# A change to a kernel

A Trainium2 kernel in Tile for eight cores. Each change is traced through the code before it is run; then its result is given, and at the end why.

## The inputs

From the reference program:

~~~python
D_MODEL = 2048
BATCH = 1
SEQ = 256
DEPTH = 1
CHUNK = 64
Q_BLOCK = 128
MIX_WIDTH = D_MODEL
MLA_HEADS = 8
MLA_Q_RANK = 512
MLA_KV_RANK = 256
MLA_NOPE_DIM = 128
MLA_ROPE_DIM = 64
MLA_V_DIM = 128
FOX_HEADS = 8
FOX_HEAD_DIM = 128
D_FF = 5632
MACARON_WEIGHT = 0.5
ROPE_THETA = 10000.0
EPS = 1e-6
N_MOD = 9
FOX_WIDTH = FOX_HEADS * FOX_HEAD_DIM
IN_SIZES = (MLA_Q_RANK, MLA_KV_RANK, MLA_ROPE_DIM, FOX_WIDTH, FOX_WIDTH, FOX_WIDTH, FOX_HEADS)
IN_WIDTH = sum(IN_SIZES)
IN_OFFSETS = tuple(int(v) for v in np.cumsum(IN_SIZES)[:-1])
kernel_name = "hybrid_mla_fox_macaron_adaln_block"
_drawn_inputs = setup_float32
def setup_float32(seed: int = 0) -> dict:
    key = jax.random.key(0)
    ks = jax.random.split(key, 32)
    f32 = jnp.float32
    L, D = DEPTH, D_MODEL
    def w(k, shape, fan_in, mult=1.0):
        return jax.random.normal(k, shape, f32) * (mult * fan_in ** -0.5)
    def gain(k, dim):
        return 1.0 + 0.05 * jax.random.normal(k, (L, dim), f32)
    return {
        "x": jax.random.normal(ks[0], (BATCH, SEQ, D), f32),
        "c": jax.random.normal(ks[1], (BATCH, D), f32),
        "w_ada": w(ks[2], (L, D, N_MOD * D), D, 0.5),
        "b_ada": 0.02 * jax.random.normal(ks[3], (L, N_MOD * D), f32),
        "g_ffn1_pre": gain(ks[4], D),
        "g_ffn1_post": gain(ks[5], D),
        "w1_gate": w(ks[6], (L, D, D_FF), D),
        "w1_up": w(ks[7], (L, D, D_FF), D),
        "w1_down": w(ks[8], (L, D_FF, D), D_FF),
        "g_mix_pre": gain(ks[9], D),
        "g_mix_post": gain(ks[10], D),
        "w_in": w(ks[11], (L, D, IN_WIDTH), D),
        "b_forget": jax.random.uniform(ks[12], (L, FOX_HEADS), f32, 1.0, 4.0),
        "g_q_a": gain(ks[13], MLA_Q_RANK),
        "w_uq": w(ks[14], (L, MLA_Q_RANK, MLA_HEADS * (MLA_NOPE_DIM + MLA_ROPE_DIM)), MLA_Q_RANK),
        "g_kv_a": gain(ks[15], MLA_KV_RANK),
        "w_ukv": w(ks[16], (L, MLA_KV_RANK, MLA_HEADS * (MLA_NOPE_DIM + MLA_V_DIM)), MLA_KV_RANK),
        "w_o": w(ks[17], (L, MIX_WIDTH, D), MIX_WIDTH),
        "g_ffn2_pre": gain(ks[18], D),
        "g_ffn2_post": gain(ks[19], D),
        "w2_gate": w(ks[20], (L, D, D_FF), D),
        "w2_up": w(ks[21], (L, D, D_FF), D),
        "w2_down": w(ks[22], (L, D_FF, D), D_FF),
    }
def setup_float32(seed=0):
    import zlib
    import numpy as np
    out = dict(_drawn_inputs(seed))
    spreads = {}
    factors = {'g_ffn1_pre': 5.306,
     'g_ffn1_post': 6.992,
     'g_mix_pre': 3.447,
     'g_mix_post': 3.882,
     'g_q_a': 8.0,
     'g_kv_a': 6.447,
     'g_ffn2_pre': 5.647,
     'g_ffn2_post': 8.0}
    for name, (base, spread) in spreads.items():
        noise = np.random.default_rng([zlib.crc32(name.encode()), seed]).standard_normal(out[name].shape)
        drawn = base * np.exp(spread * noise) if base else spread * noise
        out[name] = __import__('jax').numpy.asarray(drawn.astype(out[name].dtype))
    for name, factor in factors.items():
        out[name] = (out[name] * factor).astype(out[name].dtype)
    return out
def setup_inputs():
    return {k: jnp.asarray(v).astype(jnp.bfloat16) for k, v in setup_float32(0).items()}
~~~

## The kernel

This version passes the check below.

~~~python
import math
import numpy as np
import ml_dtypes
import concourse.bass as bass
from concourse import mybir
F32 = mybir.dt.float32
BF = mybir.dt.bfloat16
FH = mybir.dt.float16
AF = mybir.ActivationFunctionType
OP = mybir.AluOpType
AX = mybir.AxisListType
P = 128
D = 2048
KD = 16
NF = 6
EPS = 1e-6
AHEAD = 2.35
NEG = -1e30
def input_shard_spec():
    a = ("core_a", "core_b", "hbm")
    spec = {}
    for n in ("w1_gate", "w1_up", "w2_gate", "w2_up"):
        spec[n] = (None, None, a)
    for n in ("w1_down", "w2_down"):
        spec[n] = (None, a, None)
    return spec
def _consts():
    i = np.arange(P)
    ident = np.eye(P)
    chunk = np.where((i[None, :] // 64) <= (i[:, None] // 64), 0.0, NEG)
    causal = np.where(i[None, :] <= i[:, None], 0.0, NEG)
    cb = np.concatenate([ident, chunk, causal], axis=1).astype(ml_dtypes.bfloat16)
    s = -math.sqrt(128.0)
    tri = np.where(i[:, None] <= i[None, :], s, 0.0)
    u = np.concatenate([tri, np.full((P, P), s)], axis=1)
    half = 32
    inv = (np.float32(10000.0) ** (-np.arange(half, dtype=np.float32) / np.float32(half))).astype(np.float32)
    ang = np.arange(256, dtype=np.float32)[:, None] * inv[None, :]
    cos, sin = np.cos(ang).T, np.sin(ang).T
    c64 = np.concatenate([cos, cos], 0)
    s64 = np.concatenate([-sin, sin], 0)
    t2 = np.concatenate([c64, s64], 0)
    cf = t2.astype(np.float32)
    return cb, cf
def _sel():
    e = np.zeros((104, P))
    for i in range(64):
        e[40 + i, i] = 1.0
        e[40 + (i + 32) % 64, 64 + i] = 1.0
    return e.astype(np.float16)
def kernel(tc, ins, outs):
    nc = tc.nc
    out = outs[0]
    G = [list(range(8))]
    cbn, cfn = _consts()
    cb_d = nc.inline_tensor(cbn, name="cb")
    cf_d = nc.inline_tensor(cfn, name="cf")
    import contextlib
    with contextlib.ExitStack() as st:
        sb = st.enter_context(tc.sbuf_pool(name="sb", bufs=1))
        wk = st.enter_context(tc.sbuf_pool(name="wk", bufs=2))
        wad = st.enter_context(tc.sbuf_pool(name="wad", bufs=6))
        w1p = st.enter_context(tc.sbuf_pool(name="w1p", bufs=1))
        pg = st.enter_context(tc.psum_pool(name="pg", bufs=3))
        py = st.enter_context(tc.psum_pool(name="py", bufs=2))
        ps = st.enter_context(tc.psum_pool(name="ps", bufs=3))
        def T(shape, dt, name):
            return sb.tile(shape, dt, name=name, tag=name)
        def W(shape, dt, name):
            return wk.tile(shape, dt, name=name, tag=name)
        def V(shape, dt, name):
            return w1p.tile(shape, dt, name=name, tag=name)
        nc.scalar.preload_act_table_set("natural_log_exp_and_others")
        epst = T([P, 1], F32, "epst")
        nc.vector.memset(epst[:], EPS)
        def rsqrt(o, i, scale):
            nc.scalar.activation(o, i, AF.Ln, bias=epst[:], scale=scale)
            nc.scalar.activation(o, o, AF.Exp, scale=-0.5)
        def silu(e, g, n):
            nc.scalar.activation(e[0:n, :], g, AF.Exp, scale=-1.0)
            nc.scalar.activation(e[0:n, :], e[0:n, :], AF.Ln, bias=1.0)
            nc.scalar.activation(e[0:n, :], e[0:n, :], AF.Exp, scale=-1.0)
            nc.vector.tensor_mul(e[0:n, :], e[0:n, :], g)
        def silu_mul(o, g, u, n):
            e = W([P, P], F32, "sg")
            silu(e, g, n)
            nc.vector.tensor_mul(o, e[0:n, :], u)
        st.enter_context(tc.manual_schedule(engines={mybir.EngineType.PE, mybir.EngineType.SP, mybir.EngineType.DVE, mybir.EngineType.Activation, mybir.EngineType.Pool}))
        yrecv = [[T([P, 8, 256], FH, f"yrecv{i}{a}") for a in range(2)] for i in range(2)]
        hall = [[T([P, 8, 256], FH, f"hall{i}{a}") for a in range(2)] for i in range(2)]
        vsets = [[0, 1], [2], [4, 3], [5], [7, 6], [8]]
        modall = [T([P, 8, len(v) * 2], F32, f"modall{i}") for i, v in enumerate(vsets)]
        latall = [T([104, 8, P], FH, f"latall{a}") for a in range(2)]
        wf = T([P, 8, 16], BF, "wf")
        shared = [t[:] for l in (*yrecv, *hall) for t in l] + [t[:] for t in (*modall[:5], *latall, wf)]
        nsem = 5 + 8 + 4 + 2 + 1
        ccst = st.enter_context(contextlib.ExitStack())
        cc = ccst.enter_context(tc.collective(replica_groups=G, shared_outs=shared, sems=nsem))
        semi = iter(cc.sems)
        def gather(dst, src, pattern):
            s = next(semi)
            i = cc.remote_dma_broadcast_einops(dst, src, remote_sem=s, repeat=pattern)
            cc.wait_inc(s, i, acquire=[dst])
        heavy = []
        mmo = [None]
        gate = [None]
        gates = []
        tiny = []
        def load(dst, src):
            i = nc.sync.dma_start(out=dst, in_=src)
            n = 2 * int(np.prod(dst.shape))
            us = 0.06 + n * max(1.0, 512 / (2 * dst.shape[-1])) / 360e3
            acc = 0.0
            for j, t in reversed(heavy):
                if acc >= AHEAD:
                    tc.add_manual_dep(i.ins, j.ins.name,
                                      mybir.DependencyInfo(mybir.DependencyClass.Sync, mybir.DependencyReason.DATA), reason="window")
                    break
                acc += t
            for gi in gates:
                tc.add_manual_dep(i.ins, gi.name, mybir.DependencyInfo(mybir.DependencyClass.Sync, mybir.DependencyReason.DATA), reason="gate")
            gates.clear()
            heavy.append((i, us))
            if tiny and len(heavy) > 16:
                tiny.pop(0)()
            return i
        cb = T([P, 3 * P], BF, "cb")
        nc.scalar.dma_start(out=cb[:], in_=cb_d[:, :])
        ident = cb[:, 0:P]
        identh_t = T([P, P], FH, "identh")
        nc.vector.tensor_copy(out=identh_t[:], in_=ident)
        identh = identh_t[:]
        chunkm = cb[:, P:2 * P]
        causalm = cb[:, 2 * P:3 * P]
        onesb_t = T([P, P], BF, "onesb")
        nc.vector.memset(onesb_t[:], 1.0)
        onesb = onesb_t[:]
        o256 = T([P, P], BF, "o256")
        nc.vector.memset(o256[:], 1.0 / 256)
        o512 = T([P, P], BF, "o512")
        nc.vector.memset(o512[:], 1.0 / 512)
        onesf_t = T([P, P], F32, "onesf")
        nc.vector.memset(onesf_t[:], 1.0)
        onesf = onesf_t[:]
        par = T([112, P], BF, "par")
        names = ["g_ffn1_pre", "g_ffn1_post", "g_mix_pre", "g_mix_post", "g_ffn2_pre", "g_ffn2_post"]
        nc.scalar.dma_start(out=par[0:16, :], in_=ins["c"][0, :].rearrange("(k p) -> k p", p=P))
        glr = T([8, 104], BF, "glr")
        nc.vector.memset(glr[:], 0.0)
        bown = T([9, 2, P], BF, "bown")
        bv = ins["b_ada"][0, :].rearrange("(j x) -> j x", j=9)
        x_tok = [wk.tile([P, D], BF, name="xtok", tag="big4") for a in range(2)]
        for a in range(2):
            load(x_tok[a][:], ins["x"][0, a * P:(a + 1) * P, :])
        pid = nc.sync.partition_id()
        pidv = nc.vector.partition_id()
        for n, name in enumerate(names):
            nc.gpsimd.dma_start(out=par[16 + n * 16:32 + n * 16, :], in_=ins[name][0, :].rearrange("(k p) -> k p", p=P))
        def load_ada(j):
            tt = []
            for h in range(2):
                t = wad.tile([P, 8, 256], BF, name="wada", tag="wada")
                tt.append(t)
                for e in range(2):
                    r0 = h * 1024 + e * 512
                    src = ins["w_ada"][0, r0:r0 + 512, bass.ds(pid * 256 + j * D, 256)]
                    load(t[:, e * 4:(e + 1) * 4, :], src.rearrange("(k p) c -> p k c", p=P))
            return tt
        nc.sync.dma_start(out=bown[:].rearrange("j c p -> j (c p)"), in_=bv[:, bass.ds(pid * 256, 256)])
        wa = {0: load_ada(0), 1: load_ada(1)}
        wA = T([P, KD, 768], BF, "wA")
        wB = T([P, KD, 640], BF, "wB")
        wd = T([P, 6, D], BF, "wd")
        nc.gpsimd.memset(wd[64:128, 2, :], 0.0)
        hT = [T([P, 6, P], FH, f"hT{a}") for a in range(2)]
        for a in range(2):
            nc.gpsimd.memset(hT[a][64:128, 2, :], 0.0)
        def load_gu(pre, nm, c0, n, t, off, kp):
            src = ins[f"{pre}_{nm}"][0, :, c0:c0 + n].rearrange("(k p) c -> p k c", p=P)
            for k in range(0, KD, kp):
                load(t[:, k:k + kp, off:off + n], src[:, k:k + kp, :])
                yield
        def load_d(pre, g):
            c = slice(g * 512, (g + 1) * 512)
            src = ins[f"{pre}_down"]
            load(wd[:, 0:2, c], src[0, 0:256, c].rearrange("(f p) c -> p f c", p=P))
            load(wd[0:64, 2, c], src[0, 256:320, c])
            load(wd[:, 3:5, c], src[0, 320:576, c].rearrange("(f p) c -> p f c", p=P))
            load(wd[:, 5, c], src[0, 576:704, c])
        def load_ffn(pre, ada=()):
            for _ in ffn_loads(pre, ada):
                pass
        def ffn_loads(pre, ada=()):
            for pt in (("gate", 0, 320, wA, 0, 4), ("up", 0, 256, wB, 0, 4), ("up", 256, 448, wA, 320, 2), ("gate", 320, 384, wB, 256, 2)):
                yield from load_gu(pre, *pt)
            for g in range(4):
                load_d(pre, g)
                yield
            for j in ada:
                wa[j] = load_ada(j)
                yield
        xo = T([32, D], BF, "xo")
        for a in range(2):
            nc.sync.dma_start(out=xo[a * 16:(a + 1) * 16, :], in_=ins["x"][0, bass.ds(pid * 16 + a * P, 16), :])
        wfo = T([P, 2, 8], BF, "wfo")
        bf_ = T([1, 2], BF, "bf_")
        gq, gkv = ins["g_q_a"], ins["g_kv_a"]
        cf = T([P, 2 * P], F32, "cf")
        sel = T([104, P], FH, "sel")
        sel_d = nc.inline_tensor(_sel(), name="seld")
        wfv = ins["w_in"][0, bass.ds(pid * 256, 256), 3904:3912].rearrange("(k p) c -> p k c", p=P)
        for d_, s_ in ((wfo[:], wfv), (bf_[0:1, 0:1], ins["b_forget"][0:1, bass.ds(pid, 1)]),
                       (glr[0:4, :], gq[0, 0:416].rearrange("(s p) -> s p", p=104)), (glr[4:5, 0:96], gq[0:1, 416:512]),
                       (glr[4:5, 96:104], gkv[0:1, 0:8]), (glr[5:7, :], gkv[0, 8:216].rearrange("(s p) -> s p", p=104)),
                       (glr[7:8, 0:40], gkv[0:1, 216:256]), (cf[:], cf_d[:, :]), (sel[:], sel_d[:, :])):
            tiny.append(lambda d_=d_, s_=s_: nc.sync.dma_start(out=d_, in_=s_))
        pT_ps = ps.tile([P, 112], BF, name="pT_ps", tag="ps")
        nc.tensor.transpose(pT_ps[:, 0:16], par[0:16, :], ident[0:16, 0:16])
        cond = T([P, 16], FH, "cond")
        ce = T([P, 16], F32, "ce")
        nc.scalar.activation(ce[:], pT_ps[:, 0:16], AF.Exp, scale=-1.0)
        nc.vector.tensor_scalar(out=ce[:], in0=ce[:], scalar1=1.0, scalar2=None, op0=OP.add)
        nc.vector.reciprocal(out=ce[:], in_=ce[:])
        nc.vector.tensor_mul(cond[:], ce[:], pT_ps[:, 0:16])
        pT2 = ps.tile([P, 112], BF, name="pT2", tag="ps")
        nc.tensor.transpose(pT2[:, :], par[:, :], ident[0:112, 0:112])
        gains = T([P, 6, 16], F32, "gains")
        nc.vector.tensor_copy(out=gains[:].rearrange("p a b -> p (a b)"), in_=pT2[:, 16:112])
        badaT = T([P, 9, 2], F32, "badaT")
        def load_bias():
            bT = ps.tile([P, 2, 10], BF, name="bT", tag="ps")
            for c in range(2):
                nc.tensor.transpose(bT[:, c, 0:9], bown[:, c, :], ident[0:9, 0:9])
            nc.vector.tensor_copy(out=badaT[:].rearrange("p j c -> p c j"), in_=bT[:, :, 0:9])
        rope2 = cf[:, :]
        modown = {}
        def modvec(j):
            i = [i for i, v in enumerate(vsets) if j in v][0]
            if i not in modown:
                modown[i] = W([P, 2 * len(vsets[i])], F32, f"modown{i}")
            n = vsets[i].index(j)
            pm = ps.tile([P, 2], F32, name="pm", tag="ps")
            for c in range(2):
                for k in range(KD):
                    mmo[0] = nc.tensor.matmul(pm[:, c:c + 1], lhsT=wa[j][k // 8][:, k % 8, c * P:(c + 1) * P],
                                     rhs=cond[:, k:k + 1], start=(k == 0), stop=(k == KD - 1))
            if j == 0:
                load_bias()
            nc.vector.tensor_add(modown[i][:, 2 * n:2 * n + 2], pm[:], badaT[:, j, :])
        def modsend(i):
            gather(modall[i][:], modown[i][:], "R p f -> S p R f")
        def mods(i):
            for j in vsets[i]:
                modvec(j)
            modsend(i)
        def mvec(j):
            for i, vs in enumerate(vsets):
                if j in vs:
                    n = vs.index(j)
                    return modall[i][:, :, 2 * n:2 * n + 2]
        def gain(i):
            return gains[:, i, :].rearrange("p (r c) -> p r c", c=2)
        def make_B(j_sc, gi, name):
            t = T([P, 8, 2], F32, name)
            nc.vector.scalar_tensor_tensor(out=t[:], in0=mvec(j_sc), scalar=1.0, in1=gain(gi), op0=OP.add, op1=OP.mult)
            return t[:].rearrange("p r c -> p (r c)")
        def make_A(j, gi, wgt, name):
            t = T([P, 8, 2], F32, name)
            nc.vector.scalar_tensor_tensor(out=t[:], in0=mvec(j), scalar=float(wgt), in1=gain(gi), op0=OP.mult, op1=OP.mult)
            return t[:].rearrange("p r c -> p (r c)")
        def make_S(j, name):
            t = T([P, 8, 2], F32, name)
            nc.vector.tensor_copy(out=t[:], in_=mvec(j))
            return t[:].rearrange("p r c -> p (r c)")
        xnT = [T([P, KD, P], FH, f"xnT{a}") for a in range(2)]
        h1 = xnT
        dgs = []
        for a in range(2):
            ss = W([P, 1], F32, "ss")
            junk = xnT[a][:].rearrange("p k t -> p (k t)").bitcast(BF)
            nc.scalar.activation(junk, x_tok[a][:], AF.Square, accum_out=ss[:])
            rs = W([P, 1], F32, "rs")
            rsqrt(rs[:], ss[:], 1.0 / D)
            dg = W([P, P], FH, "dg")
            nc.vector.tensor_scalar(out=dg[:], in0=ident, scalar1=rs[:], scalar2=None, op0=OP.mult)
            dgs.append(dg)
        def xprep(a, g):
            tp = py.tile([P, 4, P], F32, name="tp", tag="yp")
            for kk in range(4):
                k = g * 4 + kk
                nc.tensor.matmul(tp[:, kk, :], lhsT=x_tok[a][:, k * P:(k + 1) * P], rhs=dgs[a][:], start=True, stop=True)
            if g % 2 == 0:
                nc.scalar.copy(out=xnT[a][:, g * 4:(g + 1) * 4, :], in_=tp[:])
            else:
                nc.vector.tensor_copy(out=xnT[a][:, g * 4:(g + 1) * 4, :], in_=tp[:])
        xT = [T([P, KD, 16], F32, f"xT{a}") for a in range(2)]
        xx = [T([P, 16], F32, f"xx{a}") for a in range(2)]
        def own_x():
            tpo = ps.tile([P, KD, 32], BF, name="tpo", tag="ps")
            for k in range(KD):
                nc.tensor.transpose(tpo[:, k, :], xo[:, k * P:(k + 1) * P], ident[0:32, 0:32])
            for a in range(2):
                nc.vector.tensor_copy(out=xT[a][:], in_=tpo[:, :, a * 16:(a + 1) * 16])
        def colsums(sq, n):
            pst = ps.tile([P, n, 16], F32, name="pst", tag="ps")
            for k in range(KD):
                mmo[0] = nc.tensor.matmul(pst[:], lhsT=onesb, rhs=sq[:, :, k, :], start=(k == 0), stop=(k == KD - 1))
            return pst
        xsq = []
        def own_sq():
            sq = w1p.tile([P, 2, KD, 16], BF, name="xsq", tag="s3")
            xsq.append(sq)
            for a in range(2):
                nc.scalar.activation(sq[:, a, :, :], xT[a][:], AF.Square)
        def own_xx():
            pst = colsums(xsq[0][:], 2)
            for a in range(2):
                nc.vector.tensor_copy(out=xx[a][:], in_=pst[:, a, :])
        def warm(n):
            t = py.tile([P, 4, P], F32, name="warm", tag="yp")
            for _ in range(n):
                nc.tensor.matmul(t[:].rearrange("p a b -> p (a b)"), lhsT=ident, rhs=x_tok[0][:, 0:512], start=True, stop=True)
        xprep(0, 0)
        xprep(0, 1)
        modvec(0)
        xprep(0, 2)
        xprep(0, 3)
        modvec(1)
        modsend(0)
        for g in range(4):
            xprep(1, g)
        B1 = make_B(1, 0, "B1")
        S1 = make_S(0, "S1")
        for a in range(2):
            for k in range(KD):
                if k % 4 == 2:
                    nc.scalar.activation(h1[a][:, k, :], xnT[a][:, k, :], AF.Identity, bias=S1[:, k:k + 1], scale=B1[:, k:k + 1])
                else:
                    (nc.gpsimd if k % 4 == 3 else nc.vector).tensor_scalar(
                        out=h1[a][:, k, :], in0=xnT[a][:, k, :], scalar1=B1[:, k:k + 1], scalar2=S1[:, k:k + 1], op0=OP.mult, op1=OP.add)
        def gate_up(f, hk, a, mid=None):
            t = pg.tile([P, 2, P], F32, name="gu", tag="gu")
            gu_mm(f, hk, t, 0)
            gu_mm(f, hk, t, 1)
            if mid:
                mid()
            gu_act(f, a, t)
        def gate_up_late(f, hk, a, mid=None):
            t, tu = (pg.tile([P, 2, P], F32, name="gu", tag="gu") for _ in range(2))
            gu_mm(f, hk, t, 1)
            e = W([P, P], F32, "sg")
            silu(e, t[:, 0, :], P)
            if mid:
                mid()
            gu_mm(f, hk, tu, 0)
            nc.vector.tensor_mul(hT[a][:, f, :], e[:], tu[:, 1, :])
        def gate_up_split(f, hk, a):
            t = pg.tile([P, 2, P], F32, name="gu", tag="gu")
            gu_mm(f, hk, t, 0)
            def rest():
                gu_mm(f, hk, t, 1)
                gu_act(f, a, t)
            return rest
        def gate_up2(hkf):
            tt = [pg.tile([P, 4, P], F32, name="gu2", tag="gu") for _ in range(2)]
            for a in range(2):
                for f in range(2):
                    gu_mm(f, hkf(a), tt[f][:, 2 * a:2 * a + 2, :], 0)
            for f in range(2):
                for a in range(2):
                    gu_mm(f, hkf(a), tt[f][:, 2 * a:2 * a + 2, :], 1)
                for a in range(2):
                    gu_act(f, a, tt[f][:, 2 * a:2 * a + 2, :])
        def gu_mm(f, hk, t, w):
            def mm(u, lf):
                for k in range(KD):
                    nc.tensor.matmul(t[:, u, :], lhsT=lf(k), rhs=hk(k), start=(k == 0), stop=(k == KD - 1))
            if f < 2:
                if w == 0:
                    mm(0, lambda k: wA[:, k, f * P:(f + 1) * P])
                else:
                    mm(1, lambda k: wB[:, k, f * P:(f + 1) * P])
            elif f == 2:
                if w == 0:
                    mm(0, lambda k: wA[:, k, 256:384])
            elif w == 0:
                mm(1, lambda k: wA[:, k, f * P:(f + 1) * P])
            else:
                mm(0, lambda k: wB[:, k, (f - 1) * P:f * P])
        def gu_act(f, a, t):
            if f == 2:
                silu_mul(hT[a][0:64, f, :], t[0:64, 0, :], t[64:128, 0, :], 64)
            else:
                silu_mul(hT[a][:, f, :], t[:, 0, :], t[:, 1, :], P)
        def proj_out(i, a, terms, fill=None, evac=None, step=2):
            ysend = wk.tile([P, 8, KD, 16], FH, name="ysend", tag="big4")
            for g in range(4):
                t = py.tile([P, 4, P], F32, name="yp", tag="yp")
                for jj in range(4):
                    dk = g * 4 + jj
                    for n, (lf, rhs) in enumerate(terms):
                        mmo[0] = nc.tensor.matmul(t[:, jj, :], lhsT=lf(dk), rhs=rhs, start=(n == 0), stop=(n == len(terms) - 1))
                src = t[:].rearrange("p k (s t) -> p k s t", s=8)
                dst = ysend[:, :, g * 4:(g + 1) * 4, :].rearrange("p s k t -> p k s t")
                if evac == "both":
                    nc.scalar.copy(out=dst[:, 0:2], in_=src[:, 0:2])
                    nc.vector.tensor_copy(out=dst[:, 2:4], in_=src[:, 2:4])
                else:
                    (evac or (nc.scalar.copy if g % 2 == 0 else nc.vector.tensor_copy))(out=dst, in_=src)
                if g % step == step - 1:
                    k0, k1 = (g + 1 - step) * 4, (g + 1) * 4
                    s = next(semi)
                    o = yrecv[i][a][:, :, k0 * 16:k1 * 16]
                    inc = cc.remote_dma_broadcast_einops(o, ysend[:, :, k0:k1, :].rearrange("p s k t -> p s (k t)"),
                                                         remote_sem=s, rearrange="R p S f -> S p R f")
                    cc.wait_inc(s, inc, acquire=[o])
                if fill:
                    fill(g)
            return yrecv[i][a]
        def go(g, n=1):
            for _ in range(n):
                next(g, None)
        def reduce_dve(yr):
            y = w1p.tile([P, KD, 16], F32, name="ysum", tag="xb")
            nc.vector.tensor_reduce(out=y[:].rearrange("p k t -> p (k t)"), in_=yr[:].rearrange("p r f -> p f r"),
                                    axis=AX.X, op=OP.add)
            return y
        def reduce(yr, pool=None):
            yp = py.tile([P, KD, 16], F32, name="ysum", tag="yp") if pool else ps.tile([P, KD, 16], F32, name="ysum", tag="ps")
            for h in range(2):
                for r in range(8):
                    nc.tensor.matmul(yp[:, h * 8:(h + 1) * 8, :].rearrange("p k t -> p (k t)"), lhsT=identh,
                                     rhs=yr[:, r, h * 128:(h + 1) * 128], start=(r == 0), stop=(r == 7))
            return yp
        def bk(v):
            return v.unsqueeze(2).to_broadcast([P, KD, 16])
        def bt(v):
            return v.unsqueeze(1).to_broadcast([P, KD, 16])
        def exchange(yr, a, A, B, S, i, buf=None, pre=False, pool=None, late=False):
            x, x2 = xT[a], xx[a]
            if buf:
                tri = sb.tile([P, 3, KD, 16], F32, name="tri", tag=buf)
                xb, t, tb = (tri[:, n] for n in range(3))
            else:
                xb, t, tb = (V([P, KD, 16], F32, n)[:] for n in ("xb", "yA", "tb"))
            y = reduce(yr, pool)
            s3 = V([P, 3, KD, 16], BF, "s3")
            yield
            nc.vector.tensor_mul(t, y[:], bk(A))
            nc.scalar.activation(s3[:, 0, :, :], y[:], AF.Square)
            nc.scalar.activation(s3[:, 2, :, :], t, AF.Square)
            nc.vector.tensor_mul(s3[:, 1, :, :], x[:], t)
            if late:
                yield
                pst = colsums(s3, 3)
                yield
                r = W([P, 16], F32, "r")
                rsqrt(r[:], pst[:, 0, :], 1.0 / D)
                u = W([P, 16], F32, "u")
                nc.vector.tensor_mul(u[:], pst[:, 2, :], r[:])
                nc.vector.scalar_tensor_tensor(out=u[:], in0=pst[:, 1, :], scalar=2.0, in1=u[:], op0=OP.mult, op1=OP.add)
                nc.vector.tensor_mul(u[:], u[:], r[:])
                nc.vector.tensor_add(x2[:], u[:], x2[:])
                r2 = W([P, 16], F32, "r2")
                rsqrt(r2[:], x2[:], 1.0 / D)
                nc.vector.tensor_mul(t, t, bt(r[:]))
                nc.vector.tensor_add(x[:], x[:], t)
                nc.vector.tensor_mul(xb, x[:], bt(r2[:]))
                yield
                nc.vector.tensor_mul(xb, xb, bk(B()))
                ho = W([P, KD, 16], FH, "ho")
                nc.vector.tensor_add(ho[:], xb, bk(S()))
                gather(hall[i][a][:], ho[:].rearrange("p k t -> p (k t)"), "R p f -> S p R f")
                yield
                return
            if pre:
                yield
            B = B() if callable(B) else B
            AB = W([P, KD], F32, "AB")
            nc.vector.tensor_mul(AB[:], A, B)
            nc.vector.tensor_mul(xb, x[:], bk(B))
            nc.vector.tensor_mul(tb, y[:], bk(AB[:]))
            yield
            pst = colsums(s3, 3)
            yield
            r = W([P, 16], F32, "r")
            rsqrt(r[:], pst[:, 0, :], 1.0 / D)
            u = W([P, 16], F32, "u")
            nc.vector.tensor_mul(u[:], pst[:, 2, :], r[:])
            nc.vector.scalar_tensor_tensor(out=u[:], in0=pst[:, 1, :], scalar=2.0, in1=u[:], op0=OP.mult, op1=OP.add)
            nc.vector.tensor_mul(u[:], u[:], r[:])
            nc.vector.tensor_add(x2[:], u[:], x2[:])
            r2 = W([P, 16], F32, "r2")
            rsqrt(r2[:], x2[:], 1.0 / D)
            nc.vector.tensor_mul(tb, tb, bt(r[:]))
            nc.vector.tensor_add(xb, xb, tb)
            yield
            gate[0] = nc.vector.tensor_mul(xb, xb, bt(r2[:])).ins
            ho = W([P, KD, 16], FH, "ho")
            nc.vector.tensor_add(ho[:], xb, bk(S() if callable(S) else S))
            gather(hall[i][a][:], ho[:].rearrange("p k t -> p (k t)"), "R p f -> S p R f")
            yield
            nc.vector.tensor_mul(t, t, bt(r[:]))
            nc.vector.tensor_add(x[:], x[:], t)
            yield
        def hk_of(i, a):
            v = hall[i][a][:].rearrange("p r (k t) -> p r k t", t=16)
            return lambda k: v[:, :, k, :]
        def down(i, a, fill=None, evac=None, step=2):
            return proj_out(i, a, [((lambda dk, f=f: wd[:, f, dk * P:(dk + 1) * P]), hT[a][:, f, :]) for f in range(6)], fill, evac, step)
        wi = T([P, KD, 512], BF, "wi")
        w_in = ins["w_in"]
        QS = [(s, slice(0, 96 if s == 4 else 104)) for s in range(5)]
        KVS = [(4, slice(0, 104)), (5, slice(0, 104)), (6, slice(0, 104)), (7, slice(0, 40))]
        nc.gpsimd.memset(wi[:, :, 105:128], 0.0)
        gl = T([104, 8], F32, "gl")
        def ld_in(c0, off, n, kp):
            src = w_in[0, :, off].rearrange("(k p) c -> p k c", p=P)
            for k in range(0, KD, kp):
                load(wi[:, k:k + kp, c0:c0 + n], src[:, k:k + kp, :])
        def load_lat():
            ld_in(1, bass.ds(pid * 104, 104), 104, 8)
        def load_fox(n):
            ld_in(128 + n * 128, bass.ds(pid * 128 + 832 + n * 1024, 128), 128, 4)
        wraw_t = []
        def load_up():
            wraw = wad.tile([P, 2048], BF, name="wraw", tag="wada")
            wq = wraw[:, 0:960].rearrange("p (s c) -> p s c", c=192)
            wk_ = wraw[:, 960:1984].rearrange("p (s c) -> p s c", c=256)
            v = ins["w_uq"][0, :, bass.ds(pid * 192, 192)]
            nc.sync.dma_start(out=wq[0:104, 0:4, :], in_=v[0:416].rearrange("(s p) c -> p s c", p=104))
            nc.sync.dma_start(out=wq[0:96, 4, :], in_=v[416:512])
            v = ins["w_ukv"][0, :, bass.ds(pid * 256, 256)]
            nc.sync.dma_start(out=wk_[96:104, 0, :], in_=v[0:8])
            nc.sync.dma_start(out=wk_[0:104, 1:3, :], in_=v[8:216].rearrange("(s p) c -> p s c", p=104))
            nc.sync.dma_start(out=wk_[0:40, 3, :], in_=v[216:256])
            wraw_t.extend([wq, wk_])
        wo = T([P, 2, D], BF, "wo")
        def load_wo():
            for n in range(2):
                for c in range(0, D, 1024):
                    load(wo[:, n, c:c + 1024], ins["w_o"][0, bass.ds(pid * 128 + n * 1024, 128), c:c + 1024])
        wuqt = []
        wkv = T([104, 4, 256], FH, "wkv")
        nc.gpsimd.memset(wkv[0:96, 0, :], 0.0)
        bsel = T([1, 1], F32, "bsel")
        def prep():
            wq, wk_ = wraw_t
            wuq = sb.tile([104, 5, 256], FH, name="wuq", tag="xnT0")
            wuqt.append(wuq)
            for s, rs in QS:
                nc.vector.tensor_scalar(out=wuq[rs, s, 0:192], in0=wq[rs, s, :], scalar1=gl[rs, s:s + 1], scalar2=None, op0=OP.mult)
            for rs, ss in ((slice(0, 104), slice(0, 4)), (slice(0, 96), slice(4, 5))):
                nc.vector.tensor_copy(out=wuq[rs, ss, 192:224], in_=wuq[rs, ss, 160:192])
                nc.vector.tensor_copy(out=wuq[rs, ss, 224:256], in_=wuq[rs, ss, 128:160])
            for s, rs in [(4, slice(96, 104))] + KVS[1:]:
                nc.vector.tensor_scalar(out=wkv[rs, s - 4, :], in0=wk_[rs, s - 4, :], scalar1=gl[rs, s:s + 1], scalar2=None, op0=OP.mult)
        o256m = sb.tile([104, P], BF, name="o256m", tag="par")
        nc.gpsimd.memset(o256m[:], 0.0)
        nc.gpsimd.memset(o256m[96:104, :], 1.0 / 256)
        def prep_g():
            gather(wf[:], wfo[:].rearrange("p k c -> p (k c)"), "R p f -> S p R f")
            tg = ps.tile([104, 8], BF, name="tg", tag="ps")
            nc.tensor.transpose(tg[:], glr[:], ident[0:8, 0:8])
            nc.vector.tensor_copy(out=gl[:], in_=tg[:])
        def prep_f():
            v = wf[:].rearrange("p r (k c) -> p (r k) c", c=8)
            nc.vector.tensor_copy(out=wi[:, :, 0:1], in_=v[:, :, bass.ds(pidv, 1)])
            nc.vector.tensor_copy(out=bsel[:], in_=bf_[0:1, 0:1])
        def h1k(a):
            return lambda k: h1[a][:, k, :]
        load_ffn("w1", (2, 4, 3))
        load_up()
        H = [h1k(0), h1k(1)]
        gate_up2(lambda a: H[a])
        own_x()
        gate_up(2, H[0], 0)
        own_sq()
        gate_up(3, H[0], 0)
        gate_up(4, H[0], 0)
        own_xx()
        gate_up_late(5, H[0], 0)
        prep_g()
        rest = gate_up_split(2, H[1], 1)
        yrA = down(0, 0)
        rest()
        modvec(2)
        modsend(1)
        gate_up(3, H[1], 1)
        rest = gate_up_split(4, H[1], 1)
        A1 = make_A(2, 1, 0.5, "A1")
        exA = exchange(yrA, 0, A1, lambda: B2, lambda: S2, 0, late=True)
        go(exA, 2)
        rest()
        go(exA)
        modvec(4)
        modvec(3)
        modsend(2)
        gates.append(mmo[0].ins)
        load_lat()
        for n in (2, 0):
            load_fox(n)
        go(exA)
        gate_up_late(5, H[1], 1)
        B2, S2 = make_B(4, 2, "B2"), make_S(3, "S2")
        go(exA, 2)
        prep_f()
        prep()
        kfT, vf, kn, kr, vm, lgf, nrow = [], [], [], [], [], [], []
        SCM = 1.0 / math.sqrt(192.0)
        SCF = 1.0 / math.sqrt(128.0)
        def softmax_p(S, n, scale):
            w = n * P
            mx = W([P, 1], F32, "mx")
            nc.vector.reduce_max(out=mx[:], in_=S[:, 0:w], axis=AX.X)
            nm = W([P, 1], F32, "nm")
            nc.vector.tensor_scalar(out=nm[:], in0=mx[:], scalar1=-scale, scalar2=None, op0=OP.mult)
            pr = V([P, 256], F32, "pr")
            sm = W([P, 1], F32, "sm")
            nc.scalar.activation(pr[:, 0:w], S[:, 0:w], AF.Exp, bias=nm[:], scale=scale, accum_out=sm[:])
            rc = W([P, 1], F32, "rc")
            nc.vector.reciprocal(out=rc[:], in_=sm[:])
            pb = W([P, 256], FH, "pb")
            nc.vector.tensor_scalar(out=pb[:, 0:w], in0=pr[:, 0:w], scalar1=rc[:], scalar2=None, op0=OP.mult)
            return pb
        def attend_t(pb, n, tag):
            pt = ps.tile([P, 2, P], FH, name="pt", tag="ps")
            for b in range(n):
                nc.tensor.transpose(pt[:, b, :], pb[:, b * P:(b + 1) * P], identh)
            pT = w1p.tile([P, 2, P], FH, name="pT", tag=tag)
            nc.vector.tensor_copy(out=pT[:, 0:n, :], in_=pt[:, 0:n, :])
            return pT
        def attend(pT, n, vs):
            po = ps.tile([P, P], F32, name="po", tag="ps")
            for b in range(n):
                nc.tensor.matmul(po[:], lhsT=vs[b], rhs=pT[:, b, :], start=(b == 0), stop=(b == n - 1))
            oT = W([P, P], FH, "oT")
            nc.scalar.copy(out=oT[:], in_=po[:])
            return oT
        def mixer_half(a):
            hk = hk_of(0, a)
            def projT(c0, n):
                t = pg.tile([P, 2, P], F32, name="gu", tag="gu")
                for k in range(KD):
                    mm = nc.tensor.matmul(t[0:n, 0, :], lhsT=wi[:, k, c0:c0 + n], rhs=hk(k), start=(k == 0), stop=(k == KD - 1))
                    if k == 0:
                        lastmm[0] = mm.ins
                return t
            t = projT(0, 128)
            pe.insert(0, lastmm[0])
            lat = V([105, P], FH, "lat")
            latc[0] = nc.vector.tensor_copy(out=lat[:], in_=t[0:105, 0, :]).ins
            f96 = slice(0, 1)
            z = V([P, P], F32, "z")
            nc.vector.tensor_scalar(out=z[f96, :], in0=t[f96, 0, :], scalar1=bsel[f96, :], scalar2=None, op0=OP.add)
            gather(latall[a][:], lat[1:105, :], "R p f -> S p R f")
            az = V([P, P], F32, "az")
            nc.scalar.activation(az[f96, :], z[f96, :], AF.Abs)
            nc.scalar.activation(az[f96, :], az[f96, :], AF.Exp, scale=-1.0)
            nc.scalar.activation(az[f96, :], az[f96, :], AF.Ln, bias=1.0)
            yield
            t = projT(384, 128)
            vT = V([P, P], FH, "vT")
            nc.vector.tensor_copy(out=vT[:], in_=t[:, 0, :])
            yield
            def proj_k():
                t = projT(256, 128)
                kf = T([P, P], FH, f"kf{a}")
                nc.scalar.copy(out=kf[:], in_=t[:, 0, :])
                kfT.append(kf)
            tQ = projT(128, 128)
            if a == 1:
                proj_k()
            tv = ps.tile([P, P], FH, name="tv", tag="ps")
            nc.tensor.transpose(tv[:], vT[:], identh)
            v = T([P, P], FH, f"vf{a}")
            nc.vector.tensor_copy(out=v[:], in_=tv[:])
            vf.append(v)
            yield
            L = latall[a]
            wuq = wuqt[0]
            sq = V([104, 8, P], BF, "lsq")
            nc.scalar.activation(sq[:, 4:8, :], L[:, 4:8, :], AF.Square)
            nc.vector.tensor_mul(sq[:, 0:4, :], L[:, 0:4, :], L[:, 0:4, :])
            qf = V([P, P], FH, "qf")
            nc.scalar.copy(out=qf[:], in_=tQ[:, 0, :])
            nc.vector.scalar_tensor_tensor(out=z[f96, :], in0=z[f96, :], scalar=0.0, in1=az[f96, :], op0=OP.min, op1=OP.subtract)
            nc.vector.tensor_scalar(out=z[f96, :], in0=z[f96, :], scalar1=-math.sqrt(128.0), scalar2=None, op0=OP.mult)
            ncum = T([P, P], F32, f"ncum{a}")
            nc.vector.tensor_tensor_scan(out=ncum[f96, :], data0=onesf[f96, :], data1=z[f96, :],
                                         initial=0.0 if a == 0 else nrow[0][f96, P - 1:P], op0=OP.mult, op1=OP.add)
            nrow.append(ncum)
            tk = pg.tile([P, 3, P], F32, name="pkv", tag="gu")
            tq = pg.tile([P, 2, P], F32, name="pq", tag="gu")
            pst = ps.tile([P, 2 * P + 1], F32, name="plat", tag="ps")
            nc.tensor.matmul(tk[:, 2, :], lhsT=sel[:], rhs=L[:, 7, :], start=True, stop=True)
            for s, rs in KVS:
                nc.tensor.matmul(pst[:, 0:P], lhsT=(o256m if s == 4 else o256)[rs, :], rhs=sq[rs, s, :], start=(s == 4), stop=(s == 7))
            for s, rs in KVS:
                nc.tensor.matmul(pst[:, 2 * P:2 * P + 1], lhsT=sq[rs, s, :], rhs=(o256m if s == 4 else o256)[rs, 0:1], start=(s == 4), stop=(s == 7))
            for s, rs in QS:
                nc.tensor.matmul(pst[:, P:2 * P], lhsT=o512[rs, :], rhs=sq[rs, s, :], start=(s == 0), stop=(s == 4))
            for s, rs in KVS:
                nc.tensor.matmul(tk[:, 0, :], lhsT=wkv[rs, s - 4, 0:P], rhs=L[rs, s, :], start=(s == 4), stop=(s == 7))
            for u in range(2):
                for s, rs in QS:
                    nc.tensor.matmul(tq[:, u, :], lhsT=wuq[rs, s, u * P:(u + 1) * P], rhs=L[rs, s, :], start=(s == 0), stop=(s == 4))
            for s, rs in KVS:
                nc.tensor.matmul(tk[:, 1, :], lhsT=L[rs, s, :], rhs=wkv[rs, s - 4, P:2 * P], start=(s == 4), stop=(s == 7))
            yield
            r = V([P, 2 * P + 1], F32, "lr")
            rsqrt(r[:], pst[:], 1.0)
            rr = V([P, P], F32, "rr")
            nc.vector.tensor_mul(rr[:], rope2[:, a * P:(a + 1) * P], r[:, P:2 * P])
            k1 = w1p.tile([P, P], F32, name="k1", tag="az")
            nc.vector.tensor_mul(k1[:], tk[:, 2, :], rope2[:, a * P:(a + 1) * P])
            kr_ = T([64, P], FH, f"kr{a}")
            nc.vector.tensor_add(kr_[:], k1[0:64, :], k1[64:128, :])
            kr.append(kr_)
            k_ = T([P, P], FH, f"kn{a}")
            nc.vector.tensor_mul(k_[:], tk[:, 0, :], r[:, 0:P])
            kn.append(k_)
            v_ = T([P, P], FH, f"vm{a}")
            nc.scalar.activation(v_[:], tk[:, 1, :], AF.Copy, scale=r[:, 2 * P:2 * P + 1])
            vm.append(v_)
            qm = V([P, P], FH, "qm")
            nc.vector.tensor_mul(qm[:], tq[:, 0, :], r[:, P:2 * P])
            rt = V([P, P], F32, "rt")
            nc.vector.tensor_mul(rt[:], tq[:, 1, :], rr[:])
            qr = V([64, P], FH, "qr")
            nc.vector.tensor_add(qr[:], rt[0:64, :], rt[64:128, :])
            yield
            if a == 0:
                proj_k()
            S = ps.tile([P, 256], F32, name="S", tag="ps")
            for b in range(a + 1):
                o = S[:, b * P:(b + 1) * P]
                nc.tensor.matmul(o, lhsT=qm[:], rhs=kn[b][:], start=True, stop=False)
                if b == a:
                    nc.tensor.matmul(o, lhsT=ident, rhs=chunkm, start=False, stop=False)
                nc.tensor.matmul(o, lhsT=qr[:], rhs=kr[b][:], start=False, stop=True)
            yield
            pbM = softmax_p(S, a + 1, SCM)
            yield
            Sf = ps.tile([P, 256], F32, name="S", tag="ps")
            for b in range(a + 1):
                o = Sf[:, b * P:(b + 1) * P]
                nc.tensor.matmul(o, lhsT=qf[:], rhs=kfT[b][:], start=True, stop=False)
                if b == a:
                    nc.tensor.matmul(o, lhsT=ident, rhs=causalm, start=False, stop=False)
                nc.tensor.matmul(o, lhsT=onesf[f96, :], rhs=nrow[b][f96, :], start=False, stop=True)
            yield
            pbF = softmax_p(Sf, a + 1, SCF)
            yield
            pM = attend_t(pbM, a + 1, "pT")
            pF = attend_t(pbF, a + 1, "rt")
            yield
            oM = attend(pM, a + 1, [t[:] for t in vm])
            yield
            oF = attend(pF, a + 1, [t[:] for t in vf])
            yield
            yr2[a] = proj_out(1, a, [((lambda dk: wo[:, 0, dk * P:(dk + 1) * P]), oM[:]),
                                     ((lambda dk: wo[:, 1, dk * P:(dk + 1) * P]), oF[:])], fillo.get(a))
            yield
        yr2 = [None, None]
        lastmm, pe, latc = [None], [], [None]
        fillo = {}
        mA, mB = mixer_half(0), mixer_half(1)
        def fillB(g):
            if g == 2:
                go(mA)
                gates.append(latc[0])
                load_fox(1)
                load_wo()
                wa[5] = load_ada(5)
                wa[7] = load_ada(7)
                wa[6] = load_ada(6)
        yrB = down(0, 1, fillB, evac=nc.scalar.copy)
        w2l = ffn_loads("w2", (8,))
        exB = exchange(yrB, 1, A1, B2, S2, 0, pool=py)
        go(mA, 2)
        warm(2)
        go(mA, 4)
        warm(1)
        go(mA, 2)
        go(exB)
        go(mA, 3)
        go(exB)
        def fill5(g):
            if g == 2:
                modvec(5)
                modsend(3)
        fillo[0] = fill5
        go(mA)
        gates.append(mmo[0].ins)
        go(exB)
        go(w2l, 8)
        go(exB, 2)
        A2 = make_A(5, 3, 1.0, "A2")
        ex2A = exchange(yr2[0], 0, A2, lambda: B3, lambda: S3, 1, "xnT1", late=True)
        modvec(7)
        go(ex2A, 2)
        modvec(6)
        modsend(4)
        warm(1)
        go(ex2A, 2)
        B3, S3 = make_B(7, 4, "B3"), make_S(6, "S3")
        go(ex2A)
        go(mB)
        gates.append(latc[0])
        go(w2l, 20)
        go(ex2A)
        go(mB, 2)
        go(exB)
        h20, h21 = hk_of(1, 0), hk_of(1, 1)
        gate_up(0, h20, 0, lambda: go(mB))
        gate_up(1, h20, 0, lambda: go(mB))
        go(mB, 3)
        t2 = pg.tile([P, 2, P], F32, name="gu", tag="gu")
        gu_mm(2, h20, t2, 0)
        go(mB)
        t3 = pg.tile([P, 2, P], F32, name="gu", tag="gu")
        gu_mm(3, h20, t3, 0)
        go(mB)
        gu_act(2, 0, t2)
        gu_mm(3, h20, t3, 1)
        go(mB, 3)
        gu_act(3, 0, t3)
        ex2B = exchange(yr2[1], 1, A2, B3, S3, 1)
        gate_up(4, h20, 0)
        gate_up_late(5, h20, 0, lambda: go(ex2B, 2))
        go(ex2B, 3)
        gates.append(gate[0])
        go(w2l, 1000)
        go(ex2B)
        ccst.close()
        yrecv.append([sb.tile([P, 8, 256], FH, name=f"yr2{a}", tag=f"yrecv0{a}") for a in range(2)])
        fin = sb.tile([64, 2, 2, 8, 256], BF, name="fin", tag="wi")
        cc = ccst.enter_context(tc.collective(replica_groups=G, shared_outs=[fin[:], modall[5][:]] + [t[:] for t in yrecv[2]], sems=11))
        semi = iter(cc.sems)
        def final(yr, a, parts):
            kp = KD // parts
            sq = V([P, 3, KD, 16], BF, "s3")
            yA = V([P, KD, 16], F32, "yA")
            if a == 0:
                ys = w1p.tile([P, KD, 16], F32, name="ysum", tag="xb")
                for h in range(2):
                    nc.vector.tensor_reduce(out=ys[:, h * 8:(h + 1) * 8, :].rearrange("p k t -> p (k t)"),
                                            in_=yr[:, :, h * 128:(h + 1) * 128].rearrange("p r f -> p f r"), axis=AX.X, op=OP.add)
                    yield
            else:
                ys = ps.tile([P, KD, 16], F32, name="ysum", tag="ps")
            pst = ps.tile([P, 16], F32, name="pst", tag="ps")
            for h in range(parts):
                c = slice(h * kp, (h + 1) * kp)
                for r in range(8 if a else 0):
                    nc.tensor.matmul(ys[:, c, :].rearrange("p k t -> p (k t)"), lhsT=identh,
                                     rhs=yr[:, r, h * kp * 16:(h + 1) * kp * 16], start=(r == 0), stop=(r == 7))
                if a == 1 and h < parts - 1:
                    warm(1)
                nc.scalar.activation(sq[:, 0, c, :], ys[:, c, :], AF.Square)
                nc.vector.tensor_mul(yA[:, c, :], ys[:, c, :], A3[:, c].unsqueeze(2).to_broadcast([P, kp, 16]))
            yield
            for k in range(KD):
                nc.tensor.matmul(pst[:], lhsT=onesb, rhs=sq[:, 0, k, :], start=(k == 0), stop=(k == KD - 1))
            r = W([P, 16], F32, "r")
            rsqrt(r[:], pst[:], 1.0 / D)
            if a == 1:
                warm(3)
            yield
            xf = W([P, 2, 16, 8], BF, "xf")
            ob = sb.tile([64, 2, 2, P], BF, name="ob", tag="xo")
            outv = out[0, a * P:(a + 1) * P, :].rearrange("t d -> (t d)").rearrange("(r h q c) -> h q r c", r=8, h=2, q=64)
            kj = lambda v: v.rearrange("p (k j) t -> p k j t", j=2)
            for h in range(2):
                ts = slice(h * 8, (h + 1) * 8)
                nc.vector.tensor_mul(yA[:, :, ts], yA[:, :, ts], r[:, ts].unsqueeze(1).to_broadcast([P, KD, 8]))
                nc.vector.tensor_add(xf[:, :, ts, :].rearrange("p j t k -> p k j t"), kj(yA[:, :, ts]), kj(xT[a][:, :, ts]))
                tp = pg.tile([64, 2, P], BF, name="tpf", tag="gu")
                for jj in range(2):
                    nc.tensor.transpose(tp[:, jj, :], xf[:, jj, ts, :].rearrange("p t k -> p (t k)"), ident)
                (nc.scalar.copy if h == 0 else nc.vector.tensor_copy)(out=ob[:, h, :, :], in_=tp[:])
                gather(fin[:, a, h, :, :], ob[:, h, :, :].rearrange("q j c -> q (j c)"), "R p f -> S p R f")
                nc.sync.dma_start(out=outv[h], in_=fin[:, a, h, :, :])
            yield
        yr = down(2, 0)
        for f in range(3):
            gate_up(f, h21, 1)
        mods(5)
        fA = final(yr, 0, 1)
        go(fA)
        A3 = make_A(8, 5, 0.5, "A3")
        gate_up(3, h21, 1)
        go(fA)
        gate_up(4, h21, 1)
        go(fA)
        gate_up_late(5, h21, 1)
        fB = final(down(2, 1, lambda g: go(fA) if g < 2 else None, step=1), 1, 4)
        go(fB, 3)
~~~

## The check

Each version is built for the chip and then run in the instruction-level simulator with its race detector on. The run must end, and the outputs must be finite and agree with the reference within bounds. A version can fail by a data race, a semaphore race, a deadlock, NaN or inf, wrong values, a read of memory that it has not written, or a refusal by the build. The simulator fills memory that was never written with NaN and refuses most reads of bytes that still belong to an earlier tile. Tile gives a tile its slot at its first write; tiles of one tag take their slots in the order in which the code first writes them, while other ready work may be reordered; a deadlock over slots is found when the kernel is built.

## Change 1, to the kernel above

~~~diff
--- before.py
+++ after.py
@@ -883,6 +883,65 @@
                 gather(fin[:, a, h, :, :], ob[:, h, :, :].rearrange("q j c -> q (j c)"), "R p f -> S p R f")
                 nc.sync.dma_start(out=outv[h], in_=fin[:, a, h, :, :])
             yield
+        def final_last(yr, a):
+            kj = lambda v: v.rearrange("p (k j) t -> p k j t", j=2)
+            outv = out[0, a * P:(a + 1) * P, :].rearrange("t d -> (t d)").rearrange("(r h q c) -> h q r c", r=8, h=2, q=64)
+            hi, lo, yb = (w1p.tile([P, 2, 16, 8], BF, name=n, tag=t) for n, t in (("hi", "rr"), ("lo", "rt"), ("yb", "pT")))
+            kv = lambda v: v.rearrange("p j t k -> p k j t")
+            nc.vector.tensor_copy(out=kv(hi[:]), in_=kj(xT[a][:]))
+            nc.vector.tensor_sub(out=kv(lo[:]), in0=kj(xT[a][:]), in1=kv(hi[:]))
+            xts = sb.tile([64, 2, 2, P], F32, name="xts", tag="xnT0")
+            ob = sb.tile([64, 2, 2, P], BF, name="ob", tag="xo")
+            yield
+            sq = V([P, 3, KD, 16], BF, "s3")
+            pst = [ps.tile([64, 1], F32, name="pst", tag="ps") for _ in range(2)]
+            half = [slice(0, 8), slice(8, 16)]
+            def sums(h):
+                for hh in range(2):
+                    for k in range(h * 4, h * 4 + 4):
+                        nc.tensor.matmul(pst[hh][:], lhsT=sqr[:, k, hh * 64:(hh + 1) * 64],
+                                         rhs=onesb[:, 0:1], start=(k == 0), stop=(k == KD - 1))
+            sqr = sb.tile([P, KD, P], BF, name="sqr", tag="xnT1")
+            for h in range(4):
+                c = slice(h * 4, h * 4 + 4)
+                ys = py.tile([P, 4, 16], F32, name="ysum", tag="yp")
+                for r in range(8):
+                    nc.tensor.matmul(ys[:].rearrange("p k t -> p (k t)"), lhsT=identh,
+                                     rhs=yr[:, r, h * 64:(h + 1) * 64], start=(r == 0), stop=(r == 7))
+                for hh in range(2):
+                    nc.scalar.activation(sqr[:, c, hh * 64:(hh + 1) * 64].rearrange("p k (t e) -> p k t e", e=8),
+                                         ys[:, :, half[hh]].unsqueeze(3).to_broadcast([P, 4, 8, 8]), AF.Square)
+                nc.vector.tensor_mul(kv(yb[:, :, :, 2 * h:2 * h + 2]), kj(ys[:]),
+                                     A3[:, c].rearrange("p (k j) -> p k j", j=2).unsqueeze(3).to_broadcast([P, 2, 2, 16]))
+                if h < 2:
+                    tx = pg.tile([64, 2, P], F32, name="tx", tag="gu")
+                    for jj in range(2):
+                        for m, v in enumerate((hi, lo)):
+                            nc.tensor.matmul(tx[:, jj, :], lhsT=v[:, jj, half[h], :].rearrange("p t k -> p (t k)"), rhs=ident,
+                                             start=(m == 0), stop=(m == 1))
+                    nc.vector.tensor_copy(out=xts[:, h, :, :], in_=tx[:])
+                elif h == 2:
+                    sums(0)
+                    sums(1)
+                    sums(2)
+                else:
+                    sums(3)
+            r = W([64, 2], F32, "rl")
+            for hh in range(2):
+                nc.scalar.activation(r[:, hh:hh + 1], pst[hh][:], AF.Ln, bias=epst[0:64, :], scale=1.0 / D)
+            nc.scalar.activation(r[:], r[:], AF.Exp, scale=-0.5)
+            tps = []
+            for h in range(2):
+                tp = pg.tile([64, 2, P], BF, name="tpf", tag="gu")
+                for jj in range(2):
+                    nc.tensor.transpose(tp[:, jj, :], yb[:, jj, half[h], :].rearrange("p t k -> p (t k)"), ident)
+                tps.append(tp)
+            for h in range(2):
+                nc.vector.scalar_tensor_tensor(out=ob[:, h, :, :], in0=tps[h][:], scalar=r[:, h:h + 1], in1=xts[:, h, :, :],
+                                               op0=OP.mult, op1=OP.add)
+                gather(fin[:, a, h, :, :], ob[:, h, :, :].rearrange("q j c -> q (j c)"), "R p f -> S p R f")
+                nc.sync.dma_start(out=outv[h], in_=fin[:, a, h, :, :])
+            yield
         yr = down(2, 0)
         for f in range(3):
             gate_up(f, h21, 1)
@@ -894,6 +953,8 @@
         go(fA)
         gate_up(4, h21, 1)
         go(fA)
-        gate_up_late(5, h21, 1)
-        fB = final(down(2, 1, lambda g: go(fA) if g < 2 else None, step=1), 1, 4)
-        go(fB, 3)
+        gate_up_late(5, h21, 1, lambda: go(fA))
+        fB = final_last(yrecv[2][1], 1)
+        go(fB)
+        down(2, 1, lambda g: go(fA) if g == 0 else None, step=1)
+        go(fB)
~~~

### Trace

1. Hunks, in order.
 - Hunk 1 adds the generator `final_last(yr, a)`. Its SBUF tiles are `hi`, `lo`, `yb` on w1p tags rr, rt, pT; `xts` on xnT0; `ob` on xo; an `sq` on s3; `sqr` on xnT1; and `r` on a new wk tag rl. Its PSUM tiles are two `pst` on ps, `ys` on yp, and `tx`, `tpf` on gu. It makes two gathers and two output DMAs.
 - Hunk 2 moves fA's fourth step into `gate_up_late(5, h21, 1, ...)` and its fifth to `g == 0`. It runs `go(fB)` before and after `down(2, 1, ..., step=1)`. `final` and its `warm` calls are no longer used for a=1.

2. Does fA still run to its end? With a=0, `final` yields after reduce h=0, after reduce h=1, after the squares, after `rsqrt`, and at the end. The trips are three plain `go(fA)`, one in `mid`, one at g=0: five, as before. `A3` is first read on the third trip, after `make_A(8, 5, ...)`. In `mid`, PE runs 16 sums into a ps tile; their `sq` was written by ACT on the trip before. The open gate tiles are on gu, so no bank is shared.

3. Semaphores, with `sems=11`: `down(2,0)` at step 2 takes 2, `mods(5)` 1, `down(2,1)` at step 1 takes 4, fA 2, fB 2. That is 11. Each send takes its own `next(semi)`, so moving fA's sends between chunk 0 and chunk 1 pairs no wait with another send's increment. All cores issue the same sequence, and fA's sends depend only on data already produced.

4. Is `xT[1]` final when the first `go(fB)` copies it? ex2B is not late: it yields after reduce, after AB, after the sums, after the xb add, after the gather, and after `nc.vector.tensor_add(x[:], x[:], t)`. The calls 2, 3 and 1 make six, so the addition precedes `hi` on the same traced tile.

5. Slots. `hi`, `lo`, `yb` each hold 2·16·8·2 = 512 bytes. rr is 128·4 = 512, rt 512, pT 2·128·2 = 512. Their earlier tiles belong to mB, which was driven through its projection before `down(2, 0)`. `xts` is 2·2·128·4 = 2048 within 4096 (last holder `wuq`); `sqr` is 16·128·2 = 4096 in xnT1, last held by ex2A's `tri`. ex2A gets 2+2+1+1 trips for five yields, so it is done.

6. Could `ob` deadlock? fB calls `tile()` for xo before fA does. The slot is taken at first write: fA's `ob` is written at g=0 of down, fB's only in the second `go(fB)`. All reads of fA's `ob` precede that in code, so its release waits on nothing of fB's.

7. `sq = V(..., "s3")` is never written or read in `final_last`. With no first write it takes no slot. The late `exchange` likewise makes a `tb` it never touches; more to the point, no access of this `sq` exists to wait on anything.

8. Space: the new tag rl is 8 bytes padded to 32, times 2 = 64. Is there room? With 32-byte padding, sb adds to 160960, wad to 24576, wk to 14592, w1p to 12576: 212704 before, 212768 after. The Trainium skill's SBUF page gives about 208 KiB usable, 212992. Headroom is narrow but positive.

9. PSUM banks: 3 gu, 2 yp, 3 ps = 8, with no new tag. In the second trip two `pst` are live and fA's is finished. Four `ys` rotate over two slots: ys 2 needs ys 0's ACT and DVE reads, both written earlier. gu gets tx0, tx1, then two tpf; tx0 and tx1 are copied out before. No cycle appears.

10. The reduction: chunk g=0 is `yrecv[2][1][:, :, 0:64]` and h=0 reads columns 0:64; h=3 reads 192:256, sent as k0=12, k1=16. Each read is after that chunk's `cc.wait_inc(..., acquire=[o])`. `ys` is [P,4,16], one accumulation of eight terms, start at r=0.

11. `sqr` for hh=1, t=0 fills columns 64..71 with ys[:, k, 8]². Output and input are [P,4,8,8], three free dims, the input with step 0. Sums use lhsT [P,64], rhs `onesb[:, 0:1]`, output [64,1]. Do interleaved groups damage each other? k=0..11 run at h=2 and 12..15 at h=3, alternating between pst[0] and pst[1]. The PSUM page says start clears a whole bank's bits on the written quadrants; the two tiles are in separate banks, and k=0 comes once per tile. `sums(2)` is after the Square of h=2. All 16 slices are written by h=3.

12. `yb`: the slice 2h:2h+2 gives [P,2,2,16] after `kv`, `kj(ys[:])` gives [P,2,2,16], and A3's four columns broadcast to the same. For h=0, dk=0..3 maps to (k,j)=(0,0),(0,1),(1,0),(1,1), and h=3 fills k=6,7. All 8 k are written before the transposes.

13. `tx`: lhsT `hi[:, jj, half[h], :]` [P,64] times bf16 `ident` yields the transpose, and lo is added to it. x is recovered to about 16 bits. jj=1's start clears bits after jj=0's group has finished, which loses no data. `tx` is 1024 bytes, in one bank.

14. The last operation takes `tps[h]` in PSUM, scalar r[:, h:h+1] in SBUF and `xts` in SBUF, all starting at partition 0, 64 rows. Only one tensor input is in PSUM, which the PSUM page permits. r is exp(-0.5·ln(sum/2048+eps)), row m = t·8+k holding token t's sum, repeated over k; the transposed `yb` has the same row order. So ob = r·y·A3 + x, as in `final`; bf16 rounding of `yb` is the size of the output's own. Cast points differ little.

15. Are ACT Square and DVE multiply on one `ys` bank a collision? Tile serializes same-bank accesses of two engines within a tensor, and these are traced accesses of one tile. The `pst` reads on ACT follow the PE's last sum.

16. `tensor_sub` takes fp32 and bf16 SBUF inputs, both from partition 0, which is legal for VectorE. The removed `warm` calls wrote scratch PSUM that nothing read.

17. Weighing: no fault was found. The riskiest new access is the set of `sqr` sums spread over chunks, closed by `start=(k == 0)` on separate `pst` tiles. The remaining doubts are the narrow headroom and builder rules unseen. The version is expected to pass.

Verdict before the run: it passes the check (chance of passing: 85 in 100).

### Result

The version passed the check.

## Why change 1 passed

A near version deadlocked:

~~~text
concourse.bass_interp.DeadlockException: Deadlock detected!
Tile xf_2929 (needed by I-2932, InstTensorTensor from kernel.py::878) is waiting for a slot of tag 'xf' (without tag= or offset=, a tile's tag is its name) of pool 'wk' (bufs=2); all of that tag's slots are held by hi_2846, lo_2847.
If the tiles on a line above must be live at the same time, raise bufs= for their tag or give some of them another tag.
Core 0, ins I-2934, InstMatmult from kernel.py::881 deadlocked waiting for instruction I-2932, InstTensorTensor from kernel.py::878 to complete in instruction I-2934
[cut]
~~~

From that version to this one (the hunks that bear on the fault; one other is left out):

~~~diff
--- before.py
+++ after.py
@@ -887,5 +887,5 @@
             kj = lambda v: v.rearrange("p (k j) t -> p k j t", j=2)
             outv = out[0, a * P:(a + 1) * P, :].rearrange("t d -> (t d)").rearrange("(r h q c) -> h q r c", r=8, h=2, q=64)
-            hi, lo, yb = (wk.tile([P, 2, 16, 8], BF, name=n, tag=t) for n, t in (("hi", "xf"), ("lo", "xf"), ("yb", "pb")))
+            hi, lo, yb = (w1p.tile([P, 2, 16, 8], BF, name=n, tag=t) for n, t in (("hi", "rr"), ("lo", "rt"), ("yb", "pT")))
             kv = lambda v: v.rearrange("p j t k -> p k j t")
             nc.vector.tensor_copy(out=kv(hi[:]), in_=kj(xT[a][:]))
@@ -894,19 +894,22 @@
             ob = sb.tile([64, 2, 2, P], BF, name="ob", tag="xo")
             yield
-            pst = ps.tile([64, 2], F32, name="pst", tag="ps")
+            sq = V([P, 3, KD, 16], BF, "s3")
+            pst = [ps.tile([64, 1], F32, name="pst", tag="ps") for _ in range(2)]
             half = [slice(0, 8), slice(8, 16)]
             def sums(h):
                 for hh in range(2):
                     for k in range(h * 4, h * 4 + 4):
-                        nc.tensor.matmul(pst[:, hh:hh + 1], lhsT=sqr[:, k, hh * 64:(hh + 1) * 64],
+                        nc.tensor.matmul(pst[hh][:], lhsT=sqr[:, k, hh * 64:(hh + 1) * 64],
                                          rhs=onesb[:, 0:1], start=(k == 0), stop=(k == KD - 1))
             sqr = sb.tile([P, KD, P], BF, name="sqr", tag="xnT1")
             for h in range(4):
                 c = slice(h * 4, h * 4 + 4)
-                ys = ps.tile([P, 4, 16], F32, name="ysum", tag="ps")
+                ys = py.tile([P, 4, 16], F32, name="ysum", tag="yp")
                 for r in range(8):
                     nc.tensor.matmul(ys[:].rearrange("p k t -> p (k t)"), lhsT=identh,
                                      rhs=yr[:, r, h * 64:(h + 1) * 64], start=(r == 0), stop=(r == 7))
-                nc.scalar.activation(sqr[:, c, :].rearrange("p k (t e) -> p k t e", e=8), ys[:].unsqueeze(3).to_broadcast([P, 4, 16, 8]), AF.Square)
+                for hh in range(2):
+                    nc.scalar.activation(sqr[:, c, hh * 64:(hh + 1) * 64].rearrange("p k (t e) -> p k t e", e=8),
+                                         ys[:, :, half[hh]].unsqueeze(3).to_broadcast([P, 4, 8, 8]), AF.Square)
                 nc.vector.tensor_mul(kv(yb[:, :, :, 2 * h:2 * h + 2]), kj(ys[:]),
                                      A3[:, c].rearrange("p (k j) -> p k j", j=2).unsqueeze(3).to_broadcast([P, 2, 2, 16]))
@@ -950,7 +954,7 @@
         gate_up(4, h21, 1)
         go(fA)
-        gate_up_late(5, h21, 1)
+        gate_up_late(5, h21, 1, lambda: go(fA))
         fB = final_last(yrecv[2][1], 1)
         go(fB)
-        down(2, 1, lambda g: go(fA) if g < 2 else None, step=1)
+        down(2, 1, lambda g: go(fA) if g == 0 else None, step=1)
         go(fB)
~~~

The place where it could most easily have broken is the first `go(fB)`, which writes `hi` and `lo` before fA has written `xf`. Their last readers, the `tx` matmuls, come only in the second `go(fB)`, behind all of `down(2, 1, ...)` and fA's transposes on PE.

In the near version both took tag `xf` of `wk`, with two slots. The message says so: `xf_2929` waits for a slot, all "held by hi_2846, lo_2847", and matmul I-2934, fA's transpose of `xf` (line 881, two lines above the `gather` at 883), waits for I-2932, the add that writes `xf`. PE cannot reach the `tx` matmuls that would free a slot.

The line that keeps it right is `("hi", "rr"), ("lo", "rt"), ("yb", "pT")` on `w1p`. Those tags' earlier holders belong to the two mixer halves; mB gets 13 trips for 13 yields before `down(2, 0)`, and no later code claims them. Moving fA's last step to `g == 0` would not have helped alone: it still follows `go(fB)`.

The near version's single `pst` [64, 2] also interleaved two sums in one bank. By the skill's PSUM page the second group's start clears the first's bits, so the first's next matmul overwrites its partial sum (not run). `pst[hh]` removes this.

On a chip. No chip run of this version is shown, and a pass in the simulator leaves that open.

The trace in hindsight. The forecast was right. Step 5 decided it, but only in half: it checked the earlier holders of rr, rt and pT, and did not ask whether fA would claim a slot that `hi` and `lo` hold across `down(2, 1, ...)`. Step 6 asked exactly that question for `ob` alone. Step 11 did close the other real risk, two interleaved sums in one bank. Step 17 named the `sqr` sums as riskiest; the near run points to the early `hi` and `lo`.

Recounted and correct: 11 semaphores, five fA trips, six ex2B trips, and the pool sums, 212704 and 212768 bytes. The pass settles the doubt over the narrow headroom and over unseen builder rules for these operands.

To carry over. When a generator's first part writes tiles long before their readers are issued, check every later claimant of their tag that an in-order engine must serve before those readers. When sums are split into interleaved parts, check that no two open groups that each have their own start share a PSUM bank and quadrant.
